# A change to a kernel

A Trainium2 kernel in Tile. Each change is traced through the code before it is run; then its result is given, and at the end why.

## The inputs

From the reference program:

~~~python
D_MODEL = 1024
BATCH = 1
SEQ = 256
DEPTH = 4
N_MIXERS = 3
N_A = (DEPTH + 2) // 3
N_B = (DEPTH + 1) // 3
N_C = DEPTH // 3
N_HEADS = 16
HEAD_DIM = D_MODEL // N_HEADS
D_FF = ((8 * D_MODEL // 3 + 127) // 128) * 128
ROPE_THETA = 500000.0
ROT_DIM = HEAD_DIM // 4
Q_BLOCK = 128
EPS = 1e-6
NEG = -1e30
MOBA_BLOCK = 256
MOBA_TOPK = 3
MOBA_Q_CHUNK = 32
MLA_Q_RANK = 384
MLA_KV_RANK = 256
MLA_NOPE = 64
MLA_ROPE = 32
MLA_V = 64
MLA_IN = MLA_Q_RANK + MLA_KV_RANK + MLA_ROPE
kernel_name = "hybrid_sb_moba_mla_macaron"
_drawn_inputs = setup_inputs
def setup_inputs(seed: int = 0) -> dict:
    key = jax.random.key(seed)
    ks = iter(jax.random.split(key, 32))
    def w(shape, fan_in):
        return jax.random.normal(next(ks), shape, jnp.float32) * (fan_in ** -0.5)
    def gain(shape):
        return 1.0 + 0.02 * jax.random.normal(next(ks), shape, jnp.float32)
    D = D_MODEL
    return {
        "x": jax.random.normal(next(ks), (BATCH, SEQ, D), jnp.float32),
        "norm_ffn1": gain((DEPTH, D)),
        "ffn1_w_gate_up": w((DEPTH, D, 2 * D_FF), D),
        "ffn1_w_down": w((DEPTH, D_FF, D), D_FF),
        "norm_mix": gain((DEPTH, D)),
        "norm_ffn2": gain((DEPTH, D)),
        "ffn2_w_gate_up": w((DEPTH, D, 2 * D_FF), D),
        "ffn2_w_down": w((DEPTH, D_FF, D), D_FF),
        "sb_w_qkv": w((N_A, D, 3 * D), D),
        "sb_w_o": w((N_A, D, D), D),
        "moba_w_qkv": w((N_B, D, 3 * D), D),
        "moba_w_o": w((N_B, D, D), D),
        "mla_w_in": w((N_C, D, MLA_IN), D),
        "mla_q_norm": gain((N_C, MLA_Q_RANK)),
        "mla_w_uq": w((N_C, MLA_Q_RANK, N_HEADS * (MLA_NOPE + MLA_ROPE)), MLA_Q_RANK),
        "mla_kv_norm": gain((N_C, MLA_KV_RANK)),
        "mla_w_ukv": w((N_C, MLA_KV_RANK, N_HEADS * (MLA_NOPE + MLA_V)), MLA_KV_RANK),
        "mla_w_o": w((N_C, N_HEADS * MLA_V, D), N_HEADS * MLA_V),
        "final_norm": gain((D,)),
    }
def setup_inputs(seed=0):
    import zlib
    import numpy as np
    out = dict(_drawn_inputs(seed))
    spreads = {}
    factors = {'norm_ffn1': 3.4,
     'norm_mix': 2.814,
     'norm_ffn2': 4.02,
     'mla_q_norm': 8.0,
     'mla_kv_norm': 8.0,
     'final_norm': 2.913}
    for name, (base, spread) in spreads.items():
        noise = np.random.default_rng([zlib.crc32(name.encode()), seed]).standard_normal(out[name].shape)
        drawn = base * np.exp(spread * noise) if base else spread * noise
        out[name] = __import__('jax').numpy.asarray(drawn.astype(out[name].dtype))
    for name, factor in factors.items():
        out[name] = (out[name] * factor).astype(out[name].dtype)
    return out
~~~

## The kernel

This version passes the check below.

~~~python
import heapq
from contextlib import ExitStack
import numpy as np
import concourse.bass as bass
import concourse.tile as tile
from concourse import mybir
from concourse._compat import with_exitstack
F32 = mybir.dt.float32
F32R = mybir.dt.float32r
BF16 = mybir.dt.bfloat16
I32 = mybir.dt.int32
AF = mybir.ActivationFunctionType
ALU = mybir.AluOpType
AX = mybir.AxisListType
P = 128
D = 1024
SEQ = 256
DEPTH = 4
D_FF = 2816
HEADS = 16
HD = 64
NT = D // P
NF = D_FF // P
FH = NF // 2
ZC = SEQ + P
EPS = 1e-6
NEG = -1e30
ROPE_THETA = 500000.0
MOBA_ROT = 16
MLA_QR, MLA_KVR, MLA_ROPE = 384, 256, 32
MLA_QK = 96
KINDS = [i % 3 for i in range(DEPTH)]
MAXC = 2048
WARM = 7
CUTS = [0, 1, 2, 4, 6]
HALF = MAXC // 2
G_FFN1 = 0
G_MIX = G_FFN1 + DEPTH * NT
G_FFN2 = G_MIX + DEPTH * NT
G_FIN = G_FFN2 + DEPTH * NT
G_MQ = G_FIN + NT
G_MKV = G_MQ + MLA_QR // P
G_ALL = G_MKV + MLA_KVR // P
class Slots:
    def __init__(self, aps):
        self.aps = list(aps)
        self.free = list(range(len(self.aps)))
    def can(self, buf):
        return len(self.free) > buf.keep
    def take(self, buf):
        return self.aps[self.free.pop(0)]
    def give(self, buf):
        self.free.append(next(i for i, x in enumerate(self.aps) if x is buf.ap))
class Buf:
    def __init__(self, room, keep=0):
        self.room, self.keep = room, keep
        self.left = 0
        self.ap = None
class Op:
    def __init__(self, ways, prio, take, free):
        self.ways, self.prio, self.take, self.free = ways, prio, take, free
        self.succ, self.wait, self.at, self.done = [], 0, {}, False
class Program:
    OWN = {"PE": 0.0, "ACT": 0.16, "DVE": 0.13, "DMA": 2.0}
    CROSS = {"PE": 0.22, "ACT": 0.22, "DVE": 0.26, "DMA": 2.1}
    def __init__(self):
        self.ops, self.t = [], 0.0
    def op(self, eng, cost, fn, deps=(), **kw):
        return self.either({eng: (cost, fn)}, deps, **kw)
    def either(self, ways, deps=(), take=(), free=(), lead=0.0):
        x = Op(ways, self.t - lead, take, free)
        for d in deps:
            if d is not None:
                d.succ.append(x)
                x.wait += 1
        for b in free:
            b.left += 1
        self.ops.append(x)
        return x
    def pe(self, cost, fn, deps=(), **kw):
        x = self.op("PE", cost, fn, deps, **kw)
        self.t += cost
        return x
    def act(self, cols, fn, deps=(), n=1, **kw):
        return self.op("ACT", n * 0.095 + 0.00083 * cols, fn, deps, **kw)
    def dve(self, cols, fn, deps=(), n=1, **kw):
        return self.op("DVE", n * 0.07 + 0.00104 * cols, fn, deps, **kw)
    def copy(self, cols, fn, deps=(), n=1, **kw):
        return self.either({"ACT": (n * 0.095 + 0.00083 * cols, lambda: fn(self.on_act)),
                            "DVE": (n * 0.07 + 0.00104 * cols, lambda: fn(self.on_dve))}, deps, **kw)
    def emit(self):
        now, n = 0.0, 0
        free_at = dict.fromkeys(self.OWN, 0.0)
        ready = {e: [] for e in self.OWN}
        events = []
        def post(t, what):
            nonlocal n
            n += 1
            heapq.heappush(events, (t, n, what))
        for i, x in enumerate(self.ops):
            x.i = i
            x.at = dict.fromkeys(x.ways, 0.0)
            if not x.wait:
                for e in x.ways:
                    post(0.0, (x, e))
        done = 0
        while events:
            now = events[0][0]
            while events and events[0][0] <= now:
                what = heapq.heappop(events)[2]
                if isinstance(what, tuple):
                    heapq.heappush(ready[what[1]], (what[0].prio, what[0].i, what[0]))
                elif isinstance(what, Buf):
                    what.left -= 1
                    if what.left == 0:
                        what.room.give(what)
            for e, queue in ready.items():
                if free_at[e] > now:
                    continue
                put = []
                while queue:
                    q = heapq.heappop(queue)
                    x = q[2]
                    if x.done:
                        continue
                    if all(b.room.can(b) for b in x.take):
                        for b in x.take:
                            b.ap = b.room.take(b)
                        cost, fn = x.ways[e]
                        fn()
                        x.done = True
                        done += 1
                        end = now + cost
                        free_at[e] = end
                        post(end, None)
                        for b in x.free:
                            post(end + 0.1, b)
                        for s in x.succ:
                            s.wait -= 1
                            for o in s.ways:
                                s.at[o] = max(s.at[o], end + (self.OWN if o == e else self.CROSS)[e])
                                if not s.wait:
                                    post(s.at[o], (s, o))
                        break
                    put.append(q)
                for q in put:
                    heapq.heappush(queue, q)
        assert done == len(self.ops), f"ops wait for each other: {done} of {len(self.ops)}"
        return now
def fast(n, cols=SEQ):
    return n * (max(cols, 256) / 2400 + 0.0025)
@with_exitstack
def trunk_kernel(ctx: ExitStack, tc: tile.TileContext, a: dict, out: bass.AP, nsub: int = 3 * DEPTH):
    nc = tc.nc
    ctx.enter_context(tc.manual_schedule())
    cp = ctx.enter_context(tc.tile_pool(name="consts", bufs=1))
    tp = ctx.enter_context(tc.tile_pool(name="temps", bufs=4))
    pp = ctx.enter_context(tc.tile_pool(name="psum", bufs=1, space=bass.MemoryType.PSUM))
    g = Program()
    def on_act(o, i, scale=1.0):
        nc.scalar.activation(o, i, AF.Copy, scale=scale)
    def on_dve(o, i, scale=None):
        if scale is None:
            nc.vector.tensor_copy(o, i)
        else:
            nc.vector.tensor_scalar(o, i, scale, None, op0=ALU.mult)
    g.on_act, g.on_dve = on_act, on_dve
    subs = []
    for l in range(DEPTH):
        subs += [("ffn", l, 0), ("mix", l, KINDS[l]), ("ffn", l, 1)]
    subs = subs[:nsub]
    def room(n, shape, name, dt=F32):
        return Slots([cp.tile([P] + shape, dt, name=f"{name}{i}") for i in range(n)])
    psum = Slots([pp.tile([P, 512], F32, name=f"ps{i}") for i in range(8)])
    raws = room(4, [MAXC], "raw")
    whi = [cp.tile([P, HALF], F32R, name=f"whi{i}") for i in range(6)]
    full = cp.tile([P, P], F32R, name="full")
    cp.tile([P, 16], F32, name="shift")
    x2 = cp.tile([P, NT, 2, SEQ], F32R, name="x2")
    a2 = cp.tile([P, NF, 2, SEQ], F32R, name="a2")
    lows = cp.tile([P, 4 + P + 6 * HALF], F32R, name="wlo")
    full_lo = lows[:, 4:4 + P]
    parts = Slots([(whi[i], lows[:, 4 + P + i * HALF:4 + P + (i + 1) * HALF]) for i in range(6)])
    mids = room(3, [2 * ZC], "mid")
    probs = room(2, [2, ZC], "prob")
    nats = room(5, [512], "nat")
    turned = room(4, [4, SEQ], "turned")
    squares = room(2, [SEQ], "sq")
    gh = cp.tile([P, G_ALL + NT * SEQ], F32, name="gh")
    gains = gh[:, :G_ALL]
    h = gh[:, G_ALL:].rearrange("p (a b) -> p a b", a=NT)
    xh, xl = x2[:, :, 0, :], x2[:, :, 1, :]
    acc = cp.tile([P, SEQ], F32, name="acc")
    rb = cp.tile([P, 2, SEQ], F32, name="rb")
    vn = cp.tile([P, 2, D], F32, name="vn")
    krope = cp.tile([P, 2, MLA_ROPE], F32, name="krope")
    rope = cp.tile([P, 2, 2 * (MOBA_ROT + MLA_ROPE)], F32, name="rope")
    oth, otl = a2[:, :NT, 0, :], a2[:, :NT, 1, :]
    def room_in(i):
        x = a2[:, i:i + 3].rearrange("p a b c -> p (a b c)").rearrange("p (a b c) -> p a b c", a=2, b=2)
        return x[:, 0], x[:, 1]
    keeps = Slots([room_in(8), room_in(11)])
    def bank(keep=0):
        return Buf(psum, keep)
    zeros = nats.aps[0].bitcast(BF16)
    nc.vector.memset(nats.aps[0], 0.0)
    nc.scalar.activation(nats.aps[1][:, 0:1], nats.aps[0][:, 0:1], AF.Silu)
    for _ in range(WARM):
        nc.tensor.matmul(psum.aps[-1], zeros[:, :P], zeros[:, :512], start=True, stop=True)
    jp = acc[:, :P].bitcast(I32)
    identf = cp.tile([P, P], F32, name="identf")
    identb = cp.tile([P, P], BF16, name="identb")
    neg_sb = cp.tile([P, P], BF16, name="neg_sb")
    neg_sm = cp.tile([P, P], BF16, name="neg_sm")
    tri = cp.tile([P, P], F32R, name="tri")
    onesf = cp.tile([P, 2], F32, name="onesf")
    nc.gpsimd.iota(jp, pattern=[[1, P]], base=0, channel_multiplier=-1)
    nc.vector.tensor_scalar(identf, jp, 0.0, None, op0=ALU.is_equal)
    nc.vector.tensor_scalar(identb, jp, 0.0, None, op0=ALU.is_equal)
    nc.vector.tensor_scalar(neg_sb, jp, 0.0, NEG, op0=ALU.is_le, op1=ALU.mult)
    nc.vector.tensor_scalar(neg_sm, jp, 0.0, NEG, op0=ALU.is_gt, op1=ALU.mult)
    nc.vector.tensor_scalar(tri, jp, 0.0, -1.0, op0=ALU.is_le, op1=ALU.mult)
    for x in (full, full_lo):
        nc.vector.tensor_scalar(x, identf, 0.0, -1.0, op0=ALU.mult, op1=ALU.add)
    nc.vector.memset(onesf, 1.0)
    class Chunk:
        def __init__(self, ap, n, w, per, cuts=None, lead=20.0):
            self.w, self.per = w, per
            self.pieces = []
            self.ready = [None] * n
            raw = Buf(raws)
            load = None if cuts else self.load(ap, raw, 0, n, lead)
            for i in range(0, n, per):
                b = Buf(parts)
                self.pieces.append(b)
                end = min(n, i + per)
                ks = [k for k in cuts or () if i <= k < end] or [i]
                for k, e in zip(ks, ks[1:] + [end]):
                    o = load or self.load(ap, raw, k, e, lead - 3.0 * k)
                    hi = g.act((e - k) * w, self.hi_fn(raw, b, i, k, e), [o], take=[b] if k == i else [])
                    lo = g.dve((e - k) * w, self.lo_fn(raw, b, i, k, e), [hi], free=[raw])
                    for j in range(k, e):
                        self.ready[j] = lo
        def load(self, ap, raw, k, e, lead):
            w = self.w
            return g.op("DMA", (e - k) * w * 512 / 355e3,
                        lambda: nc.sync.dma_start(raw.ap[:, k * w:e * w], ap[:, k * w:e * w]),
                        take=[raw] if k == 0 else [], lead=lead)
        def hi_fn(self, raw, b, i, k, e):
            w = self.w
            return lambda: nc.scalar.activation(b.ap[0][:, (k - i) * w:(e - i) * w], raw.ap[:, k * w:e * w], AF.Copy)
        def lo_fn(self, raw, b, i, k, e):
            w = self.w
            def f():
                s = slice((k - i) * w, (e - i) * w)
                nc.vector.tensor_sub(b.ap[1][:, s], raw.ap[:, k * w:e * w], b.ap[0][:, s].bitcast(F32))
            return f
        def get(self, k):
            s = slice(k % self.per * self.w, (k % self.per + 1) * self.w)
            hi, lo = self.pieces[k // self.per].ap
            return hi[:, s], lo[:, s]
        def used(self, ks):
            return [self.pieces[i] for i in sorted({k // self.per for k in ks})]
        def deps(self, ks):
            return [self.ready[k] for k in ks]
    def runs(n, step):
        return [list(range(i, min(n, i + step))) for i in range(0, n, step)]
    def square(m, dep, lead):
        if m == 0:
            return g.act(SEQ, lambda: nc.scalar.activation(acc, h[:, m, :], AF.Square), [dep], lead=lead)
        b = Buf(squares)
        s = g.act(SEQ, lambda: nc.scalar.activation(b.ap, h[:, m, :], AF.Square), [dep], take=[b], lead=lead)
        return g.dve(SEQ, lambda: nc.vector.tensor_add(acc, acc, b.ap), [s, state["acc"]], free=[b], lead=lead)
    def prep(m, gain_at, dep, start=False):
        if gain_at is None:
            state["acc"] = square(m, dep, 2.0)
            return result(m, dep)
        gain = gains[:, gain_at + m:gain_at + m + 1]
        hi = g.act(SEQ, lambda: nc.scalar.activation(xh[:, m, :], h[:, m, :], AF.Copy, scale=gain), [dep],
                   lead=2.0)
        state["x"][m] = g.dve(SEQ + 60, lambda: nc.vector.scalar_tensor_tensor(
            xl[:, m, :], h[:, m, :], gain, xh[:, m, :].bitcast(F32), op0=ALU.mult, op1=ALU.subtract), [hi], lead=2.0)
        state["acc"] = square(m, dep, -3.0 if start else 0.0)
    results = {}
    def result(m, dep):
        if m % 4 == 0:
            results[m // 4] = ([bank(), bank()], [])
        bs, ops = results[m // 4]
        x = Buf(nats)
        gain = gains[:, G_FIN + m:G_FIN + m + 1]
        def turn():
            for t in range(2):
                nc.tensor.transpose(bs[t].ap[:, m % 4 * P:(m % 4 + 1) * P], x.ap[:, t * P:(t + 1) * P], identf)
        o = g.act(SEQ, lambda: nc.scalar.activation(x.ap[:, :SEQ], h[:, m, :], AF.Copy, scale=gain), [dep], take=[x])
        ops.append(g.op("PE", 0.22, turn, [o] + ops[-1:], take=bs if m % 4 == 0 else [], free=[x]))
    state = {"acc": None, "x": [None] * NT, "table": None, "last": []}
    def rsqrt(v, scale, keep):
        x = tp.tile([P, 2], F32, name="nx")
        t = tp.tile([P, 2], F32, name="nt")
        y = tp.tile([P, 2], F32, name="ny")
        nc.vector.tensor_scalar(x, v, -0.5 * scale, -0.5 * EPS, op0=ALU.mult, op1=ALU.add)
        nc.vector.tensor_scalar(y.bitcast(I32), x.bitcast(I32), -0.5, float(0x1EF759DF), op0=ALU.mult, op1=ALU.add)
        for i in range(3):
            for c in range(2):
                c = slice(c, c + 1)
                nc.vector.scalar_tensor_tensor(t[:, c], y[:, c], x[:, c], y[:, c], op0=ALU.mult, op1=ALU.mult)
            y2 = tp.tile([P, 2], F32, name="ny")
            nc.vector.scalar_tensor_tensor(y2, t, 1.5, y, op0=ALU.add, op1=ALU.mult)
            y = y2
        keep["r"] = y
    def norm(scales):
        b, c = bank(), bank()
        r = {}
        def sums():
            for t in range(2):
                nc.tensor.matmul(b.ap[:, t:t + 1], acc[:, t * P:(t + 1) * P], onesf[:, 0:1], start=(t == 0),
                                 stop=(t == 1), skip_group_check=True)
        def spread():
            for t in range(2):
                nc.tensor.transpose(c.ap[:, t * P:(t + 1) * P], r["r"][:, t:t + 1].to_broadcast([P, P]), identf)
        def copy(i, s):
            return lambda: nc.scalar.activation(rb[:, i, :], c.ap[:, :SEQ], AF.Copy, scale=s)
        lead = 8.0
        s = g.op("PE", 0.43, sums, [state["acc"]], take=[b], lead=lead + 2.0)
        n = g.op("DVE", 1.9, lambda: rsqrt(b.ap[:, 0:2], 1.0 / D, r), [s], free=[b], lead=lead)
        if not scales:
            return r, n, None
        p = g.op("PE", 0.22, spread, [n], take=[c], lead=lead)
        return r, n, [g.act(SEQ, copy(i, s), [p], free=[c], lead=lead) for i, s in enumerate(scales)]
    def norm_rows():
        t, z = Buf(mids), bank()
        lead = 10.0
        parted = a2[:, NF - 1].rearrange("p a b -> p (a b)")
        th, tl, tx = (slice(i * SEQ, (i + 1) * SEQ) for i in range(3))
        def high():
            nc.scalar.activation(parted[:, th], acc, AF.Copy)
        def low():
            nc.vector.tensor_sub(parted[:, tl], acc, parted[:, th].bitcast(F32))
        def sums():
            nc.tensor.matmul(z.ap, full, parted, start=True, stop=False, skip_group_check=True)
            nc.tensor.matmul(z.ap[:, :SEQ], full_lo, parted[:, tl], start=False, stop=True, skip_group_check=True)
        def newton():
            x, y, u = t.ap[:, tx], t.ap[:, th], t.ap[:, tl]
            nc.vector.tensor_scalar(x, z.ap[:, :SEQ], 0.5 / D, -0.5 * EPS, op0=ALU.mult, op1=ALU.add)
            nc.vector.tensor_scalar(y.bitcast(I32), x.bitcast(I32), -0.5, float(0x1EF759DF), op0=ALU.mult,
                                    op1=ALU.add)
            for i in range(3):
                nc.vector.tensor_mul(u, y, y)
                nc.vector.tensor_mul(u, u, x)
                nc.vector.scalar_tensor_tensor(rb[:, 0, :] if i == 2 else y, u, 1.5, y, op0=ALU.add, op1=ALU.mult)
        o = g.act(SEQ, high, [state["acc"]], lead=lead)
        o = g.dve(SEQ, low, [o], lead=lead)
        o = g.op("PE", wide_cost(1), sums, [o], take=[z, t], lead=lead)
        n = g.op("DVE", 11 * 0.4, newton, [o], free=[z, t], lead=lead)
        g.act(SEQ, lambda: nc.scalar.activation(rb[:, 1, :], rb[:, 0, :], AF.Copy, scale=0.5), [n], lead=lead)
        return n
    def table(name):
        state["table"] = g.op("ACT", 1.3, lambda: nc.scalar.preload_act_table_set(name), state["last"], lead=4.0)
        state["last"] = []
    def mm3(o, wh, wl, mh, ml, first, last):
        nc.tensor.matmul(o, wh, mh, start=first, stop=False, skip_group_check=True)
        nc.tensor.matmul(o, wh, ml, start=False, stop=False, skip_group_check=True)
        nc.tensor.matmul(o, wl, mh, start=False, stop=last, skip_group_check=True)
    def wide(o, wh, wl, m2, first, last):
        nc.tensor.matmul(o, wh, m2.rearrange("p a b -> p (a b)"), start=first, stop=False, skip_group_check=True)
        nc.tensor.matmul(o[:, :SEQ], wl, m2[:, 0, :], start=False, stop=last, skip_group_check=True)
    def wide_cost(n):
        return n * (3 * SEQ / 2400 + 0.005)
    def both(o, b, last, take=(), lead=0.0):
        x = g.act(SEQ, lambda: nc.scalar.activation(o(), b.ap[:, SEQ:], AF.Copy), [last], take=take, lead=lead)
        return g.dve(SEQ, lambda: nc.vector.tensor_add(o(), b.ap[:, :SEQ], o()), [x], free=[b], lead=lead)
    def w_proj(chunk, xs, xdeps, keep=0, step=2):
        b = bank(keep)
        last = None
        for ks in runs(NT, step):
            def f(ks=ks):
                for k in ks:
                    hi, lo = chunk.get(k)
                    for p in range(2):
                        c = slice(p * P, (p + 1) * P)
                        mm3(b.ap[:, p * SEQ:(p + 1) * SEQ], hi[:, c], lo[:, c], xs[0][:, k, :], xs[1][:, k, :],
                            k == 0 and p == 0, k == NT - 1)
            last = g.pe(fast(6 * len(ks)), f, [last] + chunk.deps(ks) + [xdeps[k] for k in ks],
                        take=[b] if ks[0] == 0 else [], free=chunk.used(ks))
        return b, last
    def x_proj(chunks, n, cols, xs, xdeps, keep=0):
        bs = [bank(keep), bank(keep)]
        per = n // len(chunks)
        last = None
        for k in range(n):
            c, kk = chunks[k // per], k % per
            def f(k=k, c=c, kk=kk):
                hi, lo = c.get(kk)
                for t in range(2):
                    o = bs[t].ap[:, :cols]
                    ts = slice(t * P, (t + 1) * P)
                    nc.tensor.matmul(o, xs[0][:, k, ts], hi, start=(k == 0), stop=False)
                    nc.tensor.matmul(o, xs[0][:, k, ts], lo, start=False, stop=False)
                    nc.tensor.matmul(o, xs[1][:, k, ts], hi, start=False, stop=(k == n - 1))
            last = g.pe(fast(6, cols), f, [last] + c.deps([kk]) + [xdeps[k]], take=bs if k == 0 else [],
                        free=c.used([kk]))
        return bs, last
    def ffn(l, which, g_next):
        gu, dn = a[f"ffn{which + 1}_gu"], a[f"ffn{which + 1}_dn"]
        rms = norm_rows()
        act = [None] * NF
        xdeps = list(state["x"])
        def gate_up(j, cuts, lead, step):
            c = Chunk(gu[l, j], NT, 2 * P, NT // 2, cuts, lead)
            bs = [bank(2), bank(2)]
            last = None
            for ks in runs(NT, step):
                def f(ks=ks):
                    for k in ks:
                        hi, lo = c.get(k)
                        for p in range(2):
                            w = slice(p * P, (p + 1) * P)
                            wide(bs[p].ap, hi[:, w], lo[:, w], x2[:, k], k == 0, k == NT - 1)
                last = g.pe(wide_cost(2 * len(ks)), f, [last] + c.deps(ks) + [xdeps[k] for k in ks],
                            take=bs if ks[0] == 0 else [], free=c.used(ks))
            return bs, last
        def evac(j, bs, last):
            t = Buf(mids)
            x = lambda: t.ap[:, :SEQ]
            v = lambda: t.ap[:, SEQ:2 * SEQ]
            o = both(x, bs[0], last, take=[t])
            u = both(v, bs[1], o)
            o = g.dve(SEQ, lambda: nc.vector.tensor_mul(x(), x(), rb[:, 0, :]), [o, rms])
            o = g.act(SEQ, lambda: nc.scalar.activation(x(), x(), AF.Silu), [o, state["table"]])
            state["last"].append(o)
            if g_next is None:
                o = g.dve(SEQ, lambda: nc.vector.tensor_mul(x(), x(), rb[:, 1, :]), [o])
            o = g.dve(SEQ, lambda: nc.vector.tensor_mul(v(), v(), x()), [o, u])
            o = g.act(SEQ, lambda: nc.scalar.activation(a2[:, j, 0, :], v(), AF.Copy), [o])
            act[j] = g.dve(SEQ, lambda: nc.vector.tensor_sub(a2[:, j, 1, :], v(), a2[:, j, 0, :].bitcast(F32)),
                           [o], free=[t])
        for j in range(NF):
            first = l == 0 and which == 0 and j < 3
            if first:
                cuts, lead = (CUTS, g.t + 60.0 - j) if j < 2 else ([0, 4], g.t + 30.0)
            else:
                cuts, lead = None, 20.0
            evac(j, *gate_up(j, cuts, lead, 1 if first else 2))
        for m in range(NT):
            b = bank()
            last = None
            for half in range(2):
                c = Chunk(dn[l, m, half], FH, P, 6)
                for fs in runs(FH, 3):
                    def f(fs=fs, half=half, c=c, b=b):
                        for f in fs:
                            j = half * FH + f
                            wide(b.ap, *c.get(f), a2[:, j], j == 0, j == NF - 1)
                    last = g.pe(wide_cost(len(fs)), f, [last] + c.deps(fs) + [act[half * FH + f] for f in fs],
                                take=[b] if half == 0 and fs[0] == 0 else [], free=c.used(fs))
            t = Buf(mids)
            y = lambda t=t: t.ap[:, :SEQ]
            o = both(y, b, last, take=[t], lead=2.0)
            if g_next is not None:
                o = g.dve(SEQ, lambda y=y: nc.vector.tensor_mul(y(), y(), rb[:, 1, :]), [o], lead=2.0)
            o = g.dve(SEQ, lambda y=y, m=m: nc.vector.tensor_add(h[:, m, :], y(), h[:, m, :]), [o], free=[t],
                      lead=2.0)
            prep(m, g_next, o)
    def out_proj(w_o, ot, g_next):
        for q in range(4):
            c = Chunk(w_o[q], NT, 2 * P, NT // 2)
            b, last = w_proj(c, (oth, otl), ot, keep=3, step=1)
            for i in range(2):
                m = 2 * q + i
                o = g.dve(SEQ, lambda b=b, i=i, m=m: nc.vector.tensor_add(
                    h[:, m, :], b.ap[:, i * SEQ:(i + 1) * SEQ], h[:, m, :]), [last], free=[b], lead=2.0)
                prep(m, g_next, o)
    def mask_in(o, mask):
        nc.tensor.matmul(o.rearrange("p (a b) -> p a b", a=2)[:, :, :P], identb,
                         mask[:, None, :].to_broadcast([P, 2, P]), start=True, stop=False, skip_group_check=True)
    def head_out(t, p, pdeps, vdeps):
        b = bank()
        def pv():
            for i in range(2):
                s = slice(i * HD, (i + 1) * HD)
                c = slice(t * P + i * HD, t * P + (i + 1) * HD)
                nc.tensor.matmul(b.ap[s, :SEQ], vn[:, 0, c], p.ap[:, i, :SEQ], start=True, stop=False,
                                 skip_group_check=True)
                nc.tensor.matmul(b.ap[s, P:SEQ], vn[:, 1, c], p.ap[:, i, SEQ:], start=False, stop=True,
                                 skip_group_check=True)
        o = g.pe(2 * (SEQ + P) / 600, pv, list(pdeps) + list(vdeps), take=[b], free=[p])
        o = g.act(SEQ, lambda: nc.scalar.activation(oth[:, t, :], b.ap[:, :SEQ], AF.Copy), [o])
        return g.dve(SEQ, lambda: nc.vector.tensor_sub(otl[:, t, :], b.ap[:, :SEQ], oth[:, t, :].bitcast(F32)), [o],
                     free=[b])
    def head_rows(x, i):
        return x[i * HD:(i + 1) * HD]
    def sb_pair(t, s, sdep, vdeps):
        z, e, w, k = (bank(1), bank(0)), Buf(mids), Buf(probs), Buf(keeps)
        def scores():
            for i in range(2):
                mask_in(z[i].ap, neg_sb)
            for i in range(2):
                x = head_rows(s.ap, i)
                nc.tensor.matmul(z[i].ap[:, :SEQ], x[:, SEQ:SEQ + P], x[:, :SEQ], start=False, stop=False,
                                 skip_group_check=True)
                nc.tensor.matmul(z[i].ap[:, SEQ:ZC], x[:, SEQ + P:], x[:, P:SEQ], start=False, stop=False,
                                 skip_group_check=True)
        ev = lambda i: e.ap[:, i * ZC:(i + 1) * ZC]
        zv = lambda i: z[i].ap[:, :ZC]
        def log1p(part):
            def f():
                if part == 0:
                    for i in range(2):
                        nc.scalar.activation(ev(i), zv(i), AF.Abs)
                    for i in range(2):
                        nc.scalar.activation(ev(i), ev(i), AF.Exp, scale=-1.0)
                nc.scalar.activation(ev(part), ev(part), AF.Ln, bias=1.0)
            return f
        def soft(i):
            nc.vector.scalar_tensor_tensor(ev(i), zv(i), 0.0, ev(i), op0=ALU.max, op1=ALU.add)
        def split(i):
            nc.vector.tensor_copy(k.ap[0][:, i, :], ev(i))
            nc.vector.tensor_sub(k.ap[1][:, i, :], ev(i), k.ap[0][:, i, :].bitcast(F32))
        def tails():
            for x in k.ap:
                for i in range(2):
                    nc.tensor.matmul(zv(i), tri, x[:, i, :], start=False, stop=False, skip_group_check=True)
                for i in range(2):
                    nc.tensor.matmul(z[i].ap[:, P:SEQ], full, x[:, i, SEQ:], start=False, stop=x is k.ap[1],
                                     skip_group_check=True)
        def weigh():
            for i in range(2):
                nc.scalar.activation(w.ap[:, i, :], zv(i), AF.Exp)
        o = g.pe(1.52, scores, [sdep], take=[*z, e, w, k], free=[s])
        l0 = g.act(5 * ZC, log1p(0), [o, state["table"]], n=5)
        l1 = g.act(ZC, log1p(1), [l0])
        d0 = g.dve(ZC + 60, lambda: soft(0), [l0])
        d1 = g.dve(ZC + 60, lambda: soft(1), [l1])
        d0 = g.dve(1.5 * ZC, lambda: split(0), [d0], n=2, free=[e])
        d1 = g.dve(1.5 * ZC, lambda: split(1), [d1], n=2, free=[e])
        o = g.pe(1.1, tails, [d0, d1], free=[k])
        o = g.act(2 * ZC, weigh, [o], n=2, free=z)
        state["last"].append(o)
        return head_out(t, w, [o], vdeps)
    def mix_sb(j, g_next):
        r, n, rbs = norm((HD ** -0.5, 1.0))
        xdeps = list(state["x"])
        ot = [None] * NT
        vdeps = {}
        def v_proj(half):
            cs = [Chunk(a["sb_v"][j, half, i], 4, 512, 2) for i in range(2)]
            bs, last = x_proj(cs, NT, 512, (xh, xl), xdeps, keep=3)
            vdeps[half] = v_out(half, bs, last, r, n)
        def qk_proj(t):
            c = Chunk(a["sb_qk"][j, t], NT, 2 * P, NT // 2)
            b, last = w_proj(c, (xh, xl), xdeps, keep=3)
            s = Buf(nats)
            o = g.dve(512, lambda: nc.vector.tensor_mul(s.ap, b.ap, rb.rearrange("p a b -> p (a b)")), [last] + rbs,
                      take=[s], free=[b])
            return s, o
        def pair(t, x):
            ot[t] = sb_pair(t, *x, vdeps[t // 4])
        q0, q1 = qk_proj(0), qk_proj(1)
        v_proj(0)
        pair(0, q0)
        pair(1, q1)
        for t in (2, 3):
            pair(t, qk_proj(t))
        q0 = qk_proj(4)
        v_proj(1)
        pair(4, q0)
        for t in (5, 6, 7):
            pair(t, qk_proj(t))
        out_proj(a["sb_o"][j], ot, g_next)
    def v_out(half, bs, last, r, n):
        return [g.copy(512, lambda put, t=t: put(vn[:, t, half * 512:(half + 1) * 512], bs[t].ap,
                                                 r["r"][:, t:t + 1]), [last, n], free=[bs[t]]) for t in range(2)]
    def softmax_pair(t, q, k, deps, vdeps, scale, used):
        z, p, w = (bank(1), bank(0)), Buf(mids), Buf(probs)
        pa = lambda i: p.ap[:, i * ZC:(i + 1) * ZC]
        tiny = {}
        def scores():
            for i in range(2):
                mask_in(z[i].ap, neg_sm)
            for i in range(2):
                nc.tensor.matmul(z[i].ap[:, :P], q(i)[:, :P], k(i)[:, :P], start=False, stop=False,
                                 skip_group_check=True)
                nc.tensor.matmul(z[i].ap[:, P:ZC], q(i)[:, P:], k(i), start=False, stop=True, skip_group_check=True)
        def peak():
            m = tp.tile([P, 2, 2], F32, name="mx")
            tiny["m"] = tp.tile([P, 2, 2], F32, name="nm")
            tiny["s"] = tp.tile([P, 2, 2], F32, name="sm")
            for i in range(2):
                nc.vector.reduce_max(m[:, 0, i:i + 1], z[i].ap[:, :P], axis=AX.X)
                nc.vector.reduce_max(m[:, 1, i:i + 1], z[i].ap[:, P:ZC], axis=AX.X)
            nc.vector.tensor_scalar(tiny["m"], m, -scale, None, op0=ALU.mult)
        halves = (slice(0, P), slice(P, ZC))
        def exps(i):
            def f():
                for n, c in enumerate(halves):
                    nc.scalar.activation(pa(i)[:, c], z[i].ap[:, c], AF.Exp, bias=tiny["m"][:, n, i:i + 1],
                                         scale=scale, accum_out=tiny["s"][:, n, i:i + 1])
            return f
        def unit(i):
            def f(put):
                for n, c in enumerate(halves):
                    put(pa(i)[:, c], pa(i)[:, c], tiny["r", i][:, n:n + 1])
            return f
        def one_over(i):
            def f():
                tiny["r", i] = tp.tile([P, 2], F32, name="rs")
                nc.vector.reciprocal(tiny["r", i], tiny["s"][:, :, i])
            return f
        def turn(i, b):
            def f():
                for c in range(0, ZC, P):
                    nc.tensor.transpose(b.ap[:, c:c + P], pa(i)[:, c:c + P], identf)
            return f
        o = g.pe(1.52, scores, deps, take=[*z, p, w], free=used)
        o = g.op("DVE", 1.2, peak, [o])
        res = []
        for i in range(2):
            e = g.act(ZC + 100, exps(i), [o, state["table"]], n=4, free=[z[i]])
            state["last"].append(e)
            d = g.op("DVE", 0.1, one_over(i), [e])
            d = g.copy(ZC, unit(i), [d], n=2)
            b = bank()
            d = g.pe(0.33, turn(i, b), [d], take=[b], free=[p])
            res.append(g.copy(ZC, lambda put, i=i, b=b: put(w.ap[:, i, :], b.ap[:, :ZC]), [d], free=[b]))
        return head_out(t, w, res, vdeps)
    def rotate(x, cs, n):
        hd = x.shape[1]
        ta = tp.tile([P, 4 * MLA_ROPE], F32, name="ra", bufs=1)[:, :hd * n].rearrange("p (a b) -> p a b", a=hd)
        tb = tp.tile([P, 4 * MLA_ROPE], F32, name="rb", bufs=1)[:, :hd * n].rearrange("p (a b) -> p a b", a=hd)
        m = n // 2
        nc.vector.tensor_mul(ta, x, cs[:, 0:1, :].to_broadcast([P, hd, n]))
        nc.vector.tensor_mul(tb, x, cs[:, 1:2, :].to_broadcast([P, hd, n]))
        nc.vector.tensor_sub(x[:, :, :m], ta[:, :, :m], tb[:, :, m:])
        nc.vector.tensor_add(x[:, :, m:], ta[:, :, m:], tb[:, :, :m])
    rope_moba = [rope[:, t, :2 * MOBA_ROT].rearrange("p (a b) -> p a b", a=2) for t in range(2)]
    rope_mla = [rope[:, t, 2 * MOBA_ROT:].rearrange("p (a b) -> p a b", a=2) for t in range(2)]
    def turn_heads(x, deps, n, rows, d):
        ops = []
        for t in range(2):
            b = bank()
            def f(t=t, b=b):
                for i in range(4):
                    nc.tensor.transpose(b.ap[:rows, i * P:(i + 1) * P], x[t].ap[:, i * rows:(i + 1) * rows], identf)
            def copy(put, t=t, b=b):
                put(d.ap[:rows, :, t * P:(t + 1) * P], b.ap[:rows].rearrange("p (a b) -> p a b", a=4))
            o = g.pe(0.44, f, [deps[t]], take=[b] + ([d] if t == 0 else []), free=[x[t]])
            ops.append(g.copy(512, copy, [o], free=[b]))
        return ops
    def mix_moba(j, g_next):
        r, n, _ = norm(())
        xdeps = list(state["x"])
        ot = [None] * NT
        def proj(part, half):
            cs = [Chunk(a["moba_qkv"][j, part, half, i], 4, 512, 2) for i in range(2)]
            return x_proj(cs, NT, 512, (xh, xl), xdeps, keep=3)
        def turned_proj(part, half):
            bs, last = proj(part, half)
            xs, deps = [], []
            for t in range(2):
                x = Buf(nats)
                def copy(put, t=t, x=x):
                    put(x.ap, bs[t].ap, r["r"][:, t:t + 1])
                def rot(t=t, x=x):
                    rotate(x.ap.rearrange("p (a b) -> p a b", a=8)[:, :, :MOBA_ROT], rope_moba[t], MOBA_ROT)
                o = g.copy(512, copy, [last, n], take=[x], free=[bs[t]])
                xs.append(x)
                deps.append(g.op("DVE", 1.0, rot, [o]))
            d = Buf(turned)
            return d, turn_heads(xs, deps, 4, P, d)
        for half in range(2):
            q, qo = turned_proj(0, half)
            k, ko = turned_proj(1, half)
            bs, last = proj(2, half)
            vdeps = v_out(half, bs, last, r, n)
            for u in range(4):
                t = 4 * half + u
                ot[t] = softmax_pair(t, lambda i, q=q, u=u: head_rows(q.ap, i)[:, u, :],
                                     lambda i, k=k, u=u: head_rows(k.ap, i)[:, u, :], qo + ko, vdeps, HD ** -0.5,
                                     [q, k])
        out_proj(a["moba_o"][j], ot, g_next)
    def mix_mla(j, g_next):
        r, n, _ = norm(())
        xdeps = list(state["x"])
        ot = [None] * NT
        lat = {"kv": (a2[:, 8:10, 0, :], a2[:, 8:10, 1, :]), "q": (a2[:, 10:13, 0, :], a2[:, 10:13, 1, :])}
        rl = {"kv": {}, "q": {}}
        rope_k = {}
        def latent(name, w_in, rank, cols, gain_at):
            cs = [Chunk(w_in[j, i], 4, cols, 2) for i in range(2)]
            bs, last = x_proj(cs, NT, cols, (xh, xl), xdeps, keep=3)
            ss, xs, deps = {}, [], []
            for t in range(2):
                x, junk = Buf(mids), a2[:, 14 + t].rearrange("p a b -> p (a b)")[:, :rank]
                def copy(t=t, x=x):
                    nc.scalar.activation(x.ap[:, :cols], bs[t].ap[:, :cols], AF.Copy, scale=r["r"][:, t:t + 1])
                def sums(t=t, x=x, junk=junk):
                    if t == 0:
                        ss["s"] = tp.tile([P, 2], F32, name="ss")
                    nc.scalar.activation(junk, x.ap[:, :rank], AF.Square,
                                         accum_out=ss["s"][:, t:t + 1])
                def rot(t=t, x=x):
                    nc.vector.tensor_copy(krope[:, t, :], x.ap[:, rank:cols])
                    rotate(krope[:, t:t + 1, :], rope_mla[t], MLA_ROPE)
                o = g.act(cols, copy, [last, n], take=[x], free=[bs[t]])
                deps.append(g.act(rank + 100, sums, [o] + deps))
                if name == "kv":
                    rope_k[t] = g.op("DVE", 0.7, rot, [o], free=[x])
                xs.append(x)
            rop = g.op("DVE", 1.9, lambda: rsqrt(ss["s"], 1.0 / rank, rl[name]), deps)
            hi, lo = lat[name]
            res = []
            for k in range(rank // P):
                b = bank()
                gain = gains[:, gain_at + k:gain_at + k + 1]
                def f(k=k, b=b):
                    for t in range(2):
                        nc.tensor.transpose(b.ap[:, t * P:(t + 1) * P], xs[t].ap[:, k * P:(k + 1) * P], identf)
                o = g.pe(0.22, f, deps, take=[b], free=xs)
                o = g.act(SEQ, lambda k=k, b=b, gain=gain: nc.scalar.activation(
                    hi[:, k, :], b.ap[:, :SEQ], AF.Copy, scale=gain), [o])
                res.append(g.dve(SEQ + 60, lambda k=k, b=b, gain=gain: nc.vector.scalar_tensor_tensor(
                    lo[:, k, :], b.ap[:, :SEQ], gain, hi[:, k, :].bitcast(F32), op0=ALU.mult, op1=ALU.subtract), [o],
                    free=[b]))
            return res, rop
        def heads(x):
            return x.ap[:, :4 * MLA_QK].rearrange("p (a b) -> p a b", a=4)
        def q_heads(u, ldeps, rop):
            c = Chunk(a["mla_uq"][j, u], 3, 384, 2)
            bs, last = x_proj([c], 3, 384, lat["q"], ldeps, keep=3)
            xs, deps = [], []
            for t in range(2):
                x = Buf(nats)
                o = g.copy(384, lambda put, t=t, x=x: put(x.ap[:, :384], bs[t].ap[:, :384], rl["q"]["r"][:, t:t + 1]),
                           [last, rop], take=[x], free=[bs[t]])
                xs.append(x)
                deps.append(g.op("DVE", 1.0, lambda t=t, x=x: rotate(heads(x)[:, :, HD:], rope_mla[t], MLA_ROPE), [o]))
            d = Buf(turned)
            return d, turn_heads(xs, deps, 4, MLA_QK, d)
        def kv_heads(u, ldeps, rop):
            c = Chunk(a["mla_ukv"][j, u], 2, 512, 2)
            bs, last = x_proj([c], 2, 512, lat["kv"], ldeps, keep=3)
            xs, deps, vdeps = [], [], []
            for t in range(2):
                x = Buf(nats)
                def src(t):
                    return bs[t].ap.rearrange("p (a b) -> p a b", a=4)
                def keys(put, t=t, x=x):
                    put(heads(x)[:, :, :HD], src(t)[:, :, :HD], rl["kv"]["r"][:, t:t + 1])
                def values(put, t=t):
                    put(vn[:, t, u * 256:(u + 1) * 256].rearrange("p (a b) -> p a b", a=4), src(t)[:, :, HD:],
                        rl["kv"]["r"][:, t:t + 1])
                def shared(put, t=t, x=x):
                    put(heads(x)[:, :, HD:], krope[:, t:t + 1, :].to_broadcast([P, 4, MLA_ROPE]))
                o = g.copy(256, keys, [last, rop], take=[x], free=[bs[t]])
                vdeps.append(g.copy(256, values, [last, rop], free=[bs[t]]))
                deps.append(g.copy(128, shared, [o, rope_k[t]]))
                xs.append(x)
            d = Buf(turned)
            return d, turn_heads(xs, deps, 4, MLA_QK, d), vdeps
        kvl = latent("kv", a["mla_kvin"], MLA_KVR, MLA_KVR + MLA_ROPE, G_MKV)
        ql = latent("q", a["mla_qin"], MLA_QR, MLA_QR, G_MQ)
        for u in range(4):
            k, ko, vdeps = kv_heads(u, *kvl)
            q, qo = q_heads(u, *ql)
            for i2 in range(2):
                t = 2 * u + i2
                ot[t] = softmax_pair(t, lambda i, q=q, i2=i2: q.ap[:MLA_QK, 2 * i2 + i, :],
                                     lambda i, k=k, i2=i2: k.ap[:MLA_QK, 2 * i2 + i, :], qo + ko, vdeps,
                                     MLA_QK ** -0.5, [q, k])
        out_proj(a["mla_o"][j], ot, g_next)
    def gain_of(i):
        if i >= len(subs):
            return None
        kind, l, w = subs[i]
        return (G_MIX if kind == "mix" else G_FFN2 if w else G_FFN1) + l * NT
    for m, e in zip(CUTS, CUTS[1:] + [NT]):
        s = slice(G_ALL + m * SEQ if m else 0, G_ALL + e * SEQ)
        x = g.op("DMA", 0.37 * (e - m), lambda s=s: nc.sync.dma_start(gh[:, s], a["gx"][:, s]), lead=61.0 - 3.0 * m)
        for i in range(m, e):
            prep(i, gain_of(0), x, True)
    g.op("DMA", 0.1, lambda: nc.sync.dma_start(rope, a["rope"]))
    for i, (kind, l, w) in enumerate(subs):
        table("silu_and_others" if kind == "ffn" else "natural_log_exp_and_others")
        if kind == "ffn":
            ffn(l, w, gain_of(i + 1))
        else:
            (mix_sb, mix_moba, mix_mla)[w](l // 3, gain_of(i + 1))
    r, n, _ = norm(())
    for i, (bs, ops) in results.items():
        for t in range(2):
            y = Buf(nats)
            def scale(t=t, b=bs[t], y=y):
                x = r["r"][:, t:t + 1]
                if t == 0:
                    nc.scalar.activation(y.ap, b.ap, AF.Copy, scale=x)
                else:
                    nc.vector.tensor_scalar(y.ap, b.ap, x, None, op0=ALU.mult)
            def store(t=t, i=i, y=y):
                nc.sync.dma_start(out[t * P:(t + 1) * P, i * 512:(i + 1) * 512], y.ap)
            o = (g.act, g.dve)[t](512, scale, [n, ops[-1]], take=[y], free=[bs[t]])
            g.op("DMA", 0.74, store, [o], free=[y])
    g.emit()
def layouts(x, norm_ffn1, ffn1_w_gate_up, ffn1_w_down, norm_mix, norm_ffn2, ffn2_w_gate_up, ffn2_w_down, sb_w_qkv,
            sb_w_o, moba_w_qkv, moba_w_o, mla_w_in, mla_q_norm, mla_w_uq, mla_kv_norm, mla_w_ukv, mla_w_o, final_norm):
    c = np.ascontiguousarray
    r = {}
    cols = [norm_ffn1.reshape(-1, P), norm_mix.reshape(-1, P), norm_ffn2.reshape(-1, P), final_norm.reshape(-1, P),
            mla_q_norm[0].reshape(-1, P), mla_kv_norm[0].reshape(-1, P)]
    xt = x[0].T.reshape(NT, P, SEQ).transpose(1, 0, 2).reshape(P, NT * SEQ)
    r["gx"] = c(np.concatenate([np.concatenate(cols, axis=0).T, xt], axis=1))
    tables = []
    pos = np.arange(SEQ, dtype=np.float32)
    for n in (MOBA_ROT, MLA_ROPE):
        inv = np.float32(ROPE_THETA) ** (-np.arange(0, n, 2, dtype=np.float32) / np.float32(n))
        ang = (pos[:, None] * inv[None, :]).astype(np.float32).astype(np.float64)
        tables += [np.cos(ang), np.cos(ang), np.sin(ang), np.sin(ang)]
    t = np.concatenate(tables, axis=1).astype(np.float32)
    r["rope"] = c(t.reshape(2, P, -1).transpose(1, 0, 2))
    for n, gu, dn in (("ffn1", ffn1_w_gate_up, ffn1_w_down), ("ffn2", ffn2_w_gate_up, ffn2_w_down)):
        w = gu.reshape(DEPTH, NT, P, 2, NF, P).transpose(0, 4, 2, 1, 3, 5)
        r[n + "_gu"] = c(w.reshape(DEPTH, NF, P, 2048))
        w = dn.reshape(DEPTH, 2, FH, P, NT, P).transpose(0, 4, 1, 3, 2, 5)
        r[n + "_dn"] = c(w.reshape(DEPTH, NT, 2, P, FH * P))
    ns = sb_w_qkv.shape[0]
    w = sb_w_qkv.reshape(ns, NT, P, 3, NT, P)
    r["sb_qk"] = c(w[:, :, :, :2].transpose(0, 4, 2, 1, 3, 5).reshape(ns, NT, P, 2048))
    def halves(w):
        return w.reshape(w.shape[0], 2, 4, P, 2, 512).transpose(0, 4, 1, 3, 2, 5).reshape(w.shape[0], 2, 2, P, 2048)
    def outs(w):
        n = w.shape[0]
        return w.reshape(n, NT, P, 4, 2 * P).transpose(0, 3, 2, 1, 4).reshape(n, 4, P, 2048)
    r["sb_v"] = c(halves(sb_w_qkv[:, :, 2 * D:]))
    r["sb_o"] = c(outs(sb_w_o))
    r["moba_qkv"] = c(np.stack([halves(moba_w_qkv[:, :, i * D:(i + 1) * D]) for i in range(3)], axis=1))
    r["moba_o"] = c(outs(moba_w_o))
    def runs(w):
        n, _, f = w.shape
        return w.reshape(n, 2, 4, P, f).transpose(0, 1, 3, 2, 4).reshape(n, 2, P, 4 * f)
    def col_groups(w, groups):
        n, k, f = w.shape
        g = f // groups
        return w.reshape(n, k // P, P, groups, g).transpose(0, 3, 2, 1, 4).reshape(n, groups, P, (k // P) * g)
    r["mla_qin"] = c(runs(mla_w_in[:, :, :MLA_QR]))
    r["mla_kvin"] = c(runs(mla_w_in[:, :, MLA_QR:]))
    r["mla_uq"] = c(col_groups(mla_w_uq, 4))
    r["mla_ukv"] = c(col_groups(mla_w_ukv, 4))
    r["mla_o"] = c(outs(mla_w_o))
    return r
def build(arrays, nsub=3 * DEPTH):
    import concourse.bacc as bacc
    nc = bacc.Bacc("TRN2", target_bir_lowering=False, num_devices=1, dynamic_dma_scratch_size=1024)
    aps = {n: nc.dram_tensor(f"in_{n}", v.shape, mybir.dt.from_np(v.dtype), kind="ExternalInput").ap()
           for n, v in arrays.items()}
    out = nc.dram_tensor("out_0", (SEQ, D), F32, kind="ExternalOutput").ap()
    with tile.TileContext(nc) as tc:
        trunk_kernel(tc, aps, out, nsub)
    return nc
def kernel(**inputs):
    from concourse.bass_utils import run_bass_kernel_spmd
    arrays = layouts(**{n: np.asarray(v) for n, v in inputs.items()})
    nc = build(arrays)
    r = run_bass_kernel_spmd(nc, [{f"in_{n}": v for n, v in arrays.items()}], core_ids=[0])
    return r.results[0]["out_0"][None]
~~~

## The check

Each version is built for the chip and then run in the instruction-level simulator with its race detector on. The run must end, and the outputs must be finite and agree with the reference within bounds. A version can fail by a data race, a semaphore race, a deadlock, NaN or inf, wrong values, a read of memory that it has not written, or a refusal by the build. The simulator fills memory that was never written with NaN and refuses most reads of bytes that still belong to an earlier tile. Tile gives a tile its slot at its first write; tiles of one tag take their slots in the order in which the code first writes them, while other ready work may be reordered; a deadlock over slots is found when the kernel is built.

## Change 1, to the kernel above

~~~diff
--- before.py
+++ after.py
@@ -298,16 +298,13 @@
         x = tp.tile([P, 2], F32, name="nx")
         t = tp.tile([P, 2], F32, name="nt")
         y = tp.tile([P, 2], F32, name="ny")
-        nc.vector.tensor_scalar(x, v, -0.5 * scale, -0.5 * EPS, op0=ALU.mult, op1=ALU.add)
-        nc.vector.tensor_scalar(y.bitcast(I32), x.bitcast(I32), -0.5, float(0x1EF759DF), op0=ALU.mult, op1=ALU.add)
-        for i in range(3):
-            for c in range(2):
-                c = slice(c, c + 1)
-                nc.vector.scalar_tensor_tensor(t[:, c], y[:, c], x[:, c], y[:, c], op0=ALU.mult, op1=ALU.mult)
-            y2 = tp.tile([P, 2], F32, name="ny")
-            nc.vector.scalar_tensor_tensor(y2, t, 1.5, y, op0=ALU.add, op1=ALU.mult)
-            y = y2
-        keep["r"] = y
+        y2 = tp.tile([P, 2], F32, name="ny")
+        nc.vector.tensor_scalar(x, v, scale, EPS, op0=ALU.mult, op1=ALU.add)
+        nc.vector.tensor_scalar(y, x, 0.0, None, op0=ALU.add)
+        nc.vector.tensor_mul(t, y, y)
+        nc.vector.scalar_tensor_tensor(t, t, -0.5, x, op0=ALU.mult, op1=ALU.mult)
+        nc.vector.scalar_tensor_tensor(y2, t, 1.5, y, op0=ALU.add, op1=ALU.mult)
+        keep["r"] = y2
     def norm(scales):
         b, c = bank(), bank()
         r = {}
@@ -341,17 +338,15 @@
             nc.tensor.matmul(z.ap[:, :SEQ], full_lo, parted[:, tl], start=False, stop=True, skip_group_check=True)
         def newton():
             x, y, u = t.ap[:, tx], t.ap[:, th], t.ap[:, tl]
-            nc.vector.tensor_scalar(x, z.ap[:, :SEQ], 0.5 / D, -0.5 * EPS, op0=ALU.mult, op1=ALU.add)
-            nc.vector.tensor_scalar(y.bitcast(I32), x.bitcast(I32), -0.5, float(0x1EF759DF), op0=ALU.mult,
-                                    op1=ALU.add)
-            for i in range(3):
-                nc.vector.tensor_mul(u, y, y)
-                nc.vector.tensor_mul(u, u, x)
-                nc.vector.scalar_tensor_tensor(rb[:, 0, :] if i == 2 else y, u, 1.5, y, op0=ALU.add, op1=ALU.mult)
+            nc.vector.tensor_scalar(x, z.ap[:, :SEQ], -1.0 / D, EPS, op0=ALU.mult, op1=ALU.add)
+            nc.vector.tensor_scalar(y, x, 0.0, None, op0=ALU.add)
+            nc.vector.tensor_mul(u, y, y)
+            nc.vector.scalar_tensor_tensor(u, u, -0.5, x, op0=ALU.mult, op1=ALU.mult)
+            nc.vector.scalar_tensor_tensor(rb[:, 0, :], u, 1.5, y, op0=ALU.add, op1=ALU.mult)
         o = g.act(SEQ, high, [state["acc"]], lead=lead)
         o = g.dve(SEQ, low, [o], lead=lead)
         o = g.op("PE", wide_cost(1), sums, [o], take=[z, t], lead=lead)
-        n = g.op("DVE", 11 * 0.4, newton, [o], free=[z, t], lead=lead)
+        n = g.op("DVE", 5 * 0.4, newton, [o], free=[z, t], lead=lead)
         g.act(SEQ, lambda: nc.scalar.activation(rb[:, 1, :], rb[:, 0, :], AF.Copy, scale=0.5), [n], lead=lead)
         return n
     def table(name):
~~~

### Trace

1. The diff, hunk by hunk.
   - Hunk 1, `rsqrt`: the scale of `x` goes from `-0.5 * scale` to `scale`. The integer bit seed becomes `y = x + 0.0`, and three Newton rounds become one. `y2` is a second tile named "ny", so there are two "ny" tiles a call instead of four. `keep["r"] = y2`.
   - Hunk 2, `newton`: the same rewrite on `t.ap` slices (`mids`), with source bank `z` and destination `rb[:, 0, :]`.
   - Hunk 3: the modelled cost goes from `11 * 0.4` to `5 * 0.4`.

2. Operands in hunk 1. Only `tensor_scalar(x, v, scale, EPS, ...)` reads `v`, which is PSUM `b.ap[:, 0:2]` from `norm` or the SBUF tile `ss["s"]` in MLA. The later ops have two SBUF inputs, all starting at partition 0. `tensor_scalar(y, x, 0.0, None, op0=ALU.add)` has one input. `scalar_tensor_tensor(t, t, -0.5, x, ...)` writes over its own input at equal addresses, element by element. All are F32 on VectorE. Nothing here is illegal.

3. First writes: `x` is written before `y` reads it, `y` before `t`, `t` before the in-place op, and `y2` last. In `newton`, `tx`, `th` and `tl` of `t.ap` are columns 0..767, the width of a mid (2*ZC = 768). `th` is written from `x` before `tensor_mul(u, y, y)`. No byte is read before it is written.

4. Slots of "ny" (`bufs=4`). MLA is the worst case: three calls make six tiles. Call 1 uses slots 0,1 and its result sits in slot 1. A second call takes 2,3. The third takes 0 for its `y`; should its `y2` take 1, it needs the first result's readers to be finished. Those readers are the `copy` ops of both latents. Could the third call be emitted before them? Each latent's `rop` has `deps` that hold its `sums`, each of which follows its `copy`; by the third call both latents' copies are emitted. The results of the second and third calls outlive the call, and the next norm follows the whole mixer through `state["acc"]`. The slots close.

5. Order between engines: `newton` still runs between `sums` and the copy to `rb[:, 1, :]`, with `[o]` and `[n]` as before. Tile derives the semaphores, and `manual_schedule` changes only the issue order. The new cost moves emission order but not dependencies, and the frees of `z` and `t` still hang on `n`. VectorE read-after-write on the same engine needs a semaphore, as the Trainium skill's VectorE page warns, and Tile supplies it from the tile accesses. No race is suggested.

6. Sign and scale of `x` in `newton`. `full` is built as `identf * 0.0 + -1.0`, so every entry is -1 and `z` holds minus the sum of squares. `z * (-1/D) + EPS` is ms + EPS, positive. In `norm`, `onesf` is 1.0, so `v * (1/D) + EPS` is also ms + EPS. Both are right as the true argument of the inverse root.

7. What does the arithmetic return? y = x; t = x²; t = -0.5·x³; y2 = (1.5 - 0.5·x³)·x = 1.5x - 0.5x⁴. This is one Newton step from the guess y = x. At x = 1 it gives 1 with slope -0.5, matching the inverse root to first order. The step converges only for 0 < x·y² < 3, that is x³ < 3, x below about 1.44. The suspicion: does the mean square stay near 1?

8. First norm: `x` is a standard normal over 1024 entries, so ms is about 1 ± 0.044. At 1.1 the formula gives 1.65 - 0.732 = 0.918 against 0.953. That is a few per cent of error, finite.

9. After FFN1 of layer 0: `norm_ffn1` gains are about 3.4, so gate and up have a standard deviation of about 3.4. Silu(gate) has a mean square near 5 to 6; times 11.6 gives about 60. The down projection with fan-in scaling keeps about 60, and the half in `rb[:, 1, :]` makes it about 15. Added to h, ms becomes about 16.

10. Second norm, `rsqrt` in `mix_sb`: x = 16 gives 24 - 0.5·65536 = -32744, where 0.25 is wanted. The result is finite but about 130000 times too large and of the wrong sign. Q is scaled by `HD ** -0.5` and K by 1; with projections of about 11, q is about 5e4 and k about 4e5, so scores reach about 1e11. `AF.Exp` with `scale=-1.0` gives 0 and `AF.Ln` with `bias=1.0` gives 0, so `soft` leaves max(z, 0).

11. `weigh` takes `AF.Exp` of z minus the tail sums. In exact arithmetic that is at most 0. At 1e11 in FP32 the rounding step is about 8192, so a small positive residue would already overflow the exponential. An inf is therefore possible here, but it depends on rounding.

12. Without that, V is about 11 · 32744, or 3.6e5, weights sum to at most 1 in a row, and `out_proj` adds about 1e5 to h. Its square, by `AF.Square`, is about 1e10 to 1e11 per entry, so ms for the second FFN is of that order for most tokens.

13. Third norm, `newton`: x ≈ 1e10 to 1e11. `u` = x² is up to 1e22, and `-0.5 * u * x` up to -5e32, still finite. The last op multiplies by `y`: about -5e39 at x = 1e10, and beyond at 1e11. FP32 ends at 3.4e38, so `rb[:, 0, :]` becomes -inf for such tokens.

14. If some token stays smaller, at x = 1e9 the result is -5e35. The gate projection times that, then the product with `up` and `rb[:, 1, :]`, passes 3.4e38 anyway. The inf then meets Silu, and products of inf with zero, or inf minus inf in the split `tensor_sub(... v() ..., a2[:, j, 0, :])`, give NaN. The fault reaches h, so the later layers carry it to `out`.

15. Weighing. Operands, slots and orders close. The arithmetic does not: one step from y = x works only near a mean square of 1, while the stream stands near 16 after the first FFN. The values are wrong by layer 0's mixer, but they grow with the fourth power and overflow by the next norm. A plain finite mismatch is the less likely outcome, because ten sublayers follow. The forecast is inf or NaN on the way and in the output.

Verdict before the run: it produces NaN or inf (chance of passing: 2 in 100).

### Result

The version produced NaN or inf.

~~~text
NonfiniteError: rb_107 has 32640 nonfinite elements, 99.609375%
~~~

## Trying a fix

Steps 7 and 13 found this: the guess `y = x` overflows in `newton` at the third norm. 32640 is 128 × 255, one 256-column half of `rb` with 255 tokens nonfinite. Both helpers need a seed that follows the exponent, and enough rounds for its error.

~~~diff
--- before.py
+++ after.py
@@ -301,8 +301,9 @@
         y2 = tp.tile([P, 2], F32, name="ny")
         nc.vector.tensor_scalar(x, v, scale, EPS, op0=ALU.mult, op1=ALU.add)
-        nc.vector.tensor_scalar(y, x, 0.0, None, op0=ALU.add)
-        nc.vector.tensor_mul(t, y, y)
-        nc.vector.scalar_tensor_tensor(t, t, -0.5, x, op0=ALU.mult, op1=ALU.mult)
-        nc.vector.scalar_tensor_tensor(y2, t, 1.5, y, op0=ALU.add, op1=ALU.mult)
+        nc.vector.tensor_scalar(y.bitcast(I32), x.bitcast(I32), -0.5, float(0x5F1FFFF9), op0=ALU.mult, op1=ALU.add)
+        for p, q, o in ((-0.703952253, 1.68191409, y), (-0.5, 1.5, y2)):
+            nc.vector.tensor_mul(t, y, y)
+            nc.vector.scalar_tensor_tensor(t, t, p, x, op0=ALU.mult, op1=ALU.mult)
+            nc.vector.scalar_tensor_tensor(o, t, q, y, op0=ALU.add, op1=ALU.mult)
         keep["r"] = y2
     def norm(scales):
@@ -340,12 +341,14 @@
             x, y, u = t.ap[:, tx], t.ap[:, th], t.ap[:, tl]
             nc.vector.tensor_scalar(x, z.ap[:, :SEQ], -1.0 / D, EPS, op0=ALU.mult, op1=ALU.add)
-            nc.vector.tensor_scalar(y, x, 0.0, None, op0=ALU.add)
-            nc.vector.tensor_mul(u, y, y)
-            nc.vector.scalar_tensor_tensor(u, u, -0.5, x, op0=ALU.mult, op1=ALU.mult)
-            nc.vector.scalar_tensor_tensor(rb[:, 0, :], u, 1.5, y, op0=ALU.add, op1=ALU.mult)
+            nc.vector.tensor_scalar(y.bitcast(I32), x.bitcast(I32), -0.5, float(0x5F1FFFF9), op0=ALU.mult,
+                                    op1=ALU.add)
+            for p, q, o in ((-0.703952253, 1.68191409, y), (-0.5, 1.5, rb[:, 0, :])):
+                nc.vector.tensor_mul(u, y, y)
+                nc.vector.scalar_tensor_tensor(u, u, p, x, op0=ALU.mult, op1=ALU.mult)
+                nc.vector.scalar_tensor_tensor(o, u, q, y, op0=ALU.add, op1=ALU.mult)
         o = g.act(SEQ, high, [state["acc"]], lead=lead)
         o = g.dve(SEQ, low, [o], lead=lead)
         o = g.op("PE", wide_cost(1), sums, [o], take=[z, t], lead=lead)
-        n = g.op("DVE", 5 * 0.4, newton, [o], free=[z, t], lead=lead)
+        n = g.op("DVE", 8 * 0.4, newton, [o], free=[z, t], lead=lead)
         g.act(SEQ, lambda: nc.scalar.activation(rb[:, 1, :], rb[:, 0, :], AF.Copy, scale=0.5), [n], lead=lead)
         return n
~~~

The bit seed halves and negates the exponent at any positive mean square. With the tuned constants the first round leaves about 6.5e-4 relative error, and the ordinary second round about 1.5 times its square, 6e-7, close to FP32 rounding. Two rounds replace three; a call still takes two "ny" tiles. What remains is the emission order under the modelled cost of eight operations, and the unprinted bounds. Both risks look small. Chance of passing: 92 in 100.

The patched version passed the check.

The pass confirms that a seed taken from the exponent, with two rounds, meets the check; the patched version was not run on a chip. The patch cures the fault. It keeps the positive `x`, the constant factor moved out of `x` into the multiply by `x`, and fewer rounds than before the change, and gives up the one-step form. The two helpers were patched together, so neither is proven alone. The error figures in the forecast were not measured. Which norm went bad first stays an inference, since the message does not name it.

## Why change 1 failed

The rule is Newton's convergence bound, 0 < x·y² < 3, which follows from the code's own arithmetic. Before the change, `float(0x1EF759DF)` set y close to the inverse root at any positive mean square, and three rounds refined it.

The finite token is likely token 0: `neg_sb` masks every key not before its query, so token 0 gets no attention output and stays near 16. A chip would be harmed too: the Trainium skill's VectorE page gives FP32 compute.

The trace in hindsight. The forecast was right. Step 7 decided it with the returned value and the bound x³ < 3. Steps 9, 10, 12 and 13 carried it to `rb[:, 0, :]`; their magnitudes are estimates, but the arithmetic on them recounts (24 - 32768 = -32744; 0.5·1e40 = 5e39). Step 1 miscounts: the diff has two hunks, and the cost line sits in the second. The result likely settles step 11: had the exponential in `weigh` overflowed, `probs` would have been bad before `rb`. It supports "most tokens" in step 12. The pass of the patched version fits step 5: the orders closed there, with the modelled cost raised to `8 * 0.4` along with the arithmetic.

To carry over. When a change replaces the seed or the round count of a Newton inverse root, check the convergence bound x·y² < 3, with x the argument of the root, at the mean square that later layers reach, not only at the first norm's input. The bound alone is not enough: the rounds must also bring the seed's error within what the check allows.
